# A change to a kernel

A Trainium2 kernel in raw Bass. Each change is traced through the code before it is run; then its result is given, and at the end why.

## The inputs

From the reference program:

~~~python
D_MODEL = 1024
BATCH = 1
SEQ = 1024
DEPTH = 1
DEC_BATCH = 8
DEC_SEQ = 4
PAST_LEN = 1024
PAGE_SIZE = 128
POOL_WIDTH = D_MODEL // 2
POOL_WINDOWS = (2, 4, 8, 16)
POOL_GROUP = POOL_WIDTH // len(POOL_WINDOWS)
POOL_HIST = max(POOL_WINDOWS) - 1
ATTN_WIDTH = D_MODEL - POOL_WIDTH
HEAD_DIM = 64
N_HEADS = ATTN_WIDTH // HEAD_DIM
IDX_HEADS = 4
IDX_DIM = 64
TOPK_MAX = 256
Q_BLOCK = 128
D_FF = 4 * D_MODEL
NORM_EPS = 1e-6
NEG_INF = -1e30
IN_SPLITS = (POOL_WIDTH, ATTN_WIDTH, ATTN_WIDTH, ATTN_WIDTH,
             IDX_HEADS * IDX_DIM, IDX_DIM, IDX_HEADS)
IN_WIDTH = sum(IN_SPLITS)
kernel_name = 'hymba_pool_dsa_hybrid_step'
_drawn_inputs = setup_inputs
def setup_inputs(seed: int = 0) -> dict:
    key = jax.random.key(seed)
    ks = jax.random.split(key, 20)
    n_pages = PAST_LEN // PAGE_SIZE
    n_used = DEC_BATCH * n_pages
    n_pool = (n_used * 5) // 4
    f32 = jnp.float32
    nrm = lambda k, s, sc=1.0: jax.random.normal(k, s, f32) * sc
    page_table = jax.random.permutation(ks[7], n_pool)[:n_used].reshape(DEC_BATCH, n_pages).astype(jnp.int32)
    return {
        'x_prompt': nrm(ks[0], (BATCH, SEQ, D_MODEL)),
        'x_sample': nrm(ks[1], (DEC_BATCH, DEC_SEQ, D_MODEL)),
        'cache_k': nrm(ks[2], (DEPTH, n_pool, PAGE_SIZE, N_HEADS, HEAD_DIM)),
        'cache_v': nrm(ks[3], (DEPTH, n_pool, PAGE_SIZE, N_HEADS, HEAD_DIM)),
        'cache_kidx': nrm(ks[4], (DEPTH, n_pool, PAGE_SIZE, IDX_DIM)),
        'state_pool': nrm(ks[5], (DEPTH, DEC_BATCH, POOL_HIST, POOL_WIDTH)),
        'page_table': page_table,
        'ln1': 1.0 + nrm(ks[8], (DEPTH, D_MODEL), 0.1),
        'w_in': nrm(ks[9], (DEPTH, D_MODEL, IN_WIDTH), D_MODEL ** -0.5),
        'w_pool': nrm(ks[10], (DEPTH, len(POOL_WINDOWS), POOL_GROUP, POOL_GROUP), POOL_GROUP ** -0.5),
        'pool_scale': 1.0 + nrm(ks[11], (DEPTH, POOL_WIDTH), 0.1),
        'w_out': nrm(ks[12], (DEPTH, D_MODEL, D_MODEL), D_MODEL ** -0.5),
        'ln2': 1.0 + nrm(ks[13], (DEPTH, D_MODEL), 0.1),
        'w_ff1': nrm(ks[14], (DEPTH, D_MODEL, D_FF), D_MODEL ** -0.5),
        'w_ff2': nrm(ks[15], (DEPTH, D_FF, D_MODEL), D_FF ** -0.5),
        'ln_f': 1.0 + nrm(ks[16], (D_MODEL,), 0.1),
    }
def setup_inputs(seed=0):
    import zlib
    import numpy as np
    out = dict(_drawn_inputs(seed))
    spreads = {}
    factors = {}
    for name, (base, spread) in spreads.items():
        noise = np.random.default_rng([zlib.crc32(name.encode()), seed]).standard_normal(out[name].shape)
        drawn = base * np.exp(spread * noise) if base else spread * noise
        out[name] = __import__('jax').numpy.asarray(drawn.astype(out[name].dtype))
    for name, factor in factors.items():
        out[name] = (out[name] * factor).astype(out[name].dtype)
    return out
~~~

## The kernel

This version passes the check below. Parts that the changes do not touch are left out, as marked.

~~~python
import concourse.bass as bass
from concourse import mybir
from contextlib import ExitStack
def hymba_pool_dsa_step(nc, x_prompt, x_sample, cache_k, cache_v, cache_kidx, state_pool, page_table,
                        ln1, w_in, w_pool, pool_scale, w_out, ln2, w_ff1, w_ff2, ln_f,
                        y_prompt, y_sample, k_prompt, v_prompt, kidx_prompt, pool_prompt,
                        k_sample, v_sample, kidx_sample, pool_sample):
    F = mybir.dt.float32
    R = mybir.dt.float32r
    I = mybir.dt.int32
    BF = mybir.dt.bfloat16
    U8 = mybir.dt.uint8
    ALU = mybir.AluOpType
    ACT = mybir.ActivationFunctionType
    P = 128
    NP, D = x_prompt.shape[1], x_prompt.shape[2]
    NB, TS = x_sample.shape[0], x_sample.shape[1]
    NS = NB * TS
    T = NP + NS
    KC = D // P
    H, DH = cache_k.shape[3], cache_k.shape[4]
    PAGE = cache_k.shape[2]
    NPG = page_table.shape[1]
    NPOOL = cache_k.shape[1]
    DI = cache_kidx.shape[3]
    AW = H * DH
    PW = state_pool.shape[3]
    HIST = state_pool.shape[2]
    IH = (w_in.shape[2] - PW - 3 * AW - DI) // (DI + 1)
# ... lines 30 to 32 left out
    TOPK = min(256, NP // 4)
    NT = NP // P + 1
    QB = NP // P
    TG = [(0, 384), (384, 384), (768, T - 768)]
    TB = [(0, 4), (4, 8), (8, 9)]
    rows = [P] * (NT - 1) + [NS]
    SK = NPG * PAGE + NS
    G = 2
    BG = NB // G
    PS = 4
    HQ = H * TS
    first_ranked = TOPK // P
# ... lines 45 to 48 left out
    ND = NR - NA
# ... lines 50 to 54 left out
    N_QI, N_KI, N_U, N_V, N_K, N_Q = 0, 2, 3, 3 + C4, 3 + 2 * C4, 3 + 3 * C4
    N_OUT = 3 + 4 * C4
    N_FF = N_OUT + KC
    FG = 4
# ... lines 59 to 72 left out
    kip_o = kidx_prompt[0, 0].rearrange("(t p) d -> p t d", p=P)
    ks_o = k_sample[0].rearrange("b t h d -> (b t) (h d)")
    vs_o = v_sample[0].rearrange("b t h d -> (b t) (h d)")
    kis_o = kidx_sample[0].rearrange("b t d -> (b t) d")
# ... lines 77 to 80 left out
    with ctx:
        base = (nc.sbuf_base + 31) // 32 * 32
        def at(name, off, shape, dt):
            return nc.alloc_sbuf_tensor_at(name, shape, dt, offset=base + off, align_bytes=16)
        A_X = 0
        A_Q = A_X + 2 * KC * T * 4
        A_K = A_Q + C4 * T * 4
        A_V = A_K + C4 * T * 4
        A_M = A_V + NT * AW * 4
        A_T = A_M + (moff[QB] + T) * 4
# ... lines 91 to 105 left out
        qiT = at("qiT", A_Q, [P, 3, T], F)
        qT = at("qT", A_Q, [P, C4, T], F)
        kT = at("kT", A_K, [P, C4, T], F)
        kidx_rows = at("kidx_rows", A_K, [P, NB, NPG, DI], F)
# ... lines 110 to 112 left out
        srel = at("srel", A_V, [P, SK], F)
        zqi = at("zqi", A_V + SK * 4, [P, 2, IH, NB * (NS + TS)], F)
        A_KT = A_V + (SK + 2 * IH * NB * (NS + TS)) * 4
        kidxT = at("kidxT", A_KT, [P, 2, NPG // 2 * PAGE], F)
        qswap = at("qswap", A_KT + NPG * PAGE * 4, [P, IH // 2, NS], F)
        hrow = at("hrow", A_V, [P, NT, D], F)
        score = at("score", A_M, [P, moff[QB] + T], F)
        SO = moff[QB]
        chunk = at("chunk", A_Q, [P, 2, 16 + T], F)
# ... lines 122 to 128 stand in the diff
        A_U = A_R + 2 * NT * P * 4 + (16 + T) * 4
# ... lines 130 to 135 stand in the diff
        assert 3 * (16 + T) * 4 + SK * 2 + P * (QB - 1) * 2 <= C4 * T * 4
        cum = at("cum", A_R + 2 * NT * P * 4, [P, SK], F)
        eq = at("eq", A_U, [P, SK], BF)
        prob = at("prob", A_T, [P, 3, NP], F)
        probT = at("probT", A_T + 3 * NP * 4, [P, 2, NP], F)
        orow = at("orow", A_T + 5 * NP * 4, [P, 2, AW], F)
        PB = BG * AW * 4
        page = [at(f"page{i}", A_T + (KC * T * 4 - PB if i == 0 else PB * (i - 1)), [P, BG, AW], F) for i in range(PS)]
        assert 5 * NP * 4 + 2 * AW * 4 <= KC * T * 4 - PB and (PS - 1) * PB + C4 * NS * 4 <= KC * T * 4 - PB
        sampT = at("sampT", A_T + (PS - 1) * PB, [P, C4, NS], F)
        w_att = at("w_att", A_T, [P, C4, D], F)
        pageT = at("pageT", A_V, [P, 2, BG, C4, PAGE], F)
        assert 2 * PB <= (NT - 1) * AW * 4
        zq = at("zq", A_M, [P, C4, NB, H, TS], F)
# ... lines 150 to 179 left out
        wq = sm("wq", [P, NT, IH])
        ws = sm("ws", [P, 1])
# ... lines 182 to 205 left out
        bank = [ctx.enter_context(nc.psum_tensor(f"bank{b}", [P, 512], F)) for b in range(8)]
        plan, uses = {}, [0] * 8
        def take(name, b):
            plan[name] = (b, uses[b])
            uses[b] += 1
        for i, (a, b_) in enumerate(TB):
            for k in range(KC):
                take(("xT", 1, i, k), k)
        take("hist", 6)
        def plan_proj(n):
            for g in range(3):
                take(("proj", n, g), 3 * (n % 2) + g)
        def plan_rows(n):
            for i in range(3):
                take(("rows", n, i), 6 + i % 2)
# ... lines 221 to 226 stand in the diff
                for j in ranked[pair:pair + 2]:
# ... lines 228 to 239 stand in the diff
            if N_V < n <= N_Q:
                plan_rows(n - 1)
        for c in range(C4):
            for g in range(3):
                take(("pool", c, g), 3 * (c % 2) + g)
        heads = [(j, h) for j in range(QB) for h in range(H)]
        def n_half(j):
            return (P * (j + 1) + 511) // 512
        def plan_qk(i):
            j, h = heads[i]
            for hf in range(n_half(j)):
                take(("qk", i, hf), 2 * (i % 2) + hf)
        def plan_pt(i):
            for hf in range(n_half(heads[i][0])):
# ... lines 254 to 284 left out
        for i, (a, b_) in enumerate(TB):
# ... lines 286 to 291 left out
        for t in range(NT):
            for i in range(2):
                take(("yT", t, i), (2 * t + i) % 6)
        def sem(name):
            return ctx.enter_context(nc.semaphore(name))
        full = [sem(f"bank{b}_full") for b in range(8)]
        free = [sem(f"bank{b}_free") for b in range(8)]
        s_const, s_ident = sem("const_loaded"), sem("ident_made")
        s_x = [sem(f"x_loaded{t}") for t in range(NT)]
        s_sq = sem("squares_summed")
        s_ms = sem("mean_square")
        s_rt = sem("root")
        s_rs = sem("rstd_steps")
        s_xsc = sem("rows_scaled")
        s_hi = sem("norm_high")
# ... lines 307 to 313 stand in the diff
        s_relu = sem("score_relu")
        s_diag = sem("scores_causal")
        s_mask01 = sem("plain_masks")
        s_kl = sem("kidx_loaded")
        s_qsw = sem("queries_swapped")
        s_zqi = sem("zqi_made")
        s_sm = sem("sample_masked")
# ... lines 321 to 346 left out
        s_wqp = sem("head_weights_part")
# ... lines 348 to 357 left out
        def wait_full(eng, name):
            b, u = plan[name]
            eng.wait_ge(full[b], u + 1)
            return bank[b]
        def wait_evac(eng, name):
            b, u = plan[name]
            eng.wait_ge(free[b], u + 1)
        def begin(pe, name):
            b, u = plan[name]
            if u:
                pe.wait_ge(free[b], u)
            return bank[b]
        def fullof(name):
            return full[plan[name][0]]
        def freeof(name):
            return free[plan[name][0]]
        def w_load(sp, n):
            if n >= 2:
                sp.wait_ge(s_wlo, n - 1)
            dst = w_raw[n % 2][:, :].rearrange("p (k n) -> p k n", k=KC)
            if n < N_OUT:
                c0 = in_cols[n]
                w = min(P, w_in.shape[2] - c0)
                sp.dma_start(dst[:, :, 0:w], win[:, :, c0:c0 + w]).then_inc(s_w[n % 2], 16)
            else:
                c0 = P * (n - N_OUT)
                sp.dma_start(dst, wout[:, :, c0:c0 + P]).then_inc(s_w[n % 2], 16)
# ... lines 385 to 391 left out
        def _(sp):
            for t in range(NT):
                src = xp[t] if t < NT - 1 else xs_d
                sp.dma_start(xrow[0:rows[t], t, :], src).then_inc(s_x[t], 16)
# ... lines 396 to 398 left out
            def pages_in(dst, src, b, p, sem_):
                r = sp.value_load(pages[0:1, b * NPG + p:b * NPG + p + 1], min_val=0, max_val=NPOOL - 1)
                sp.dma_start(dst, src[bass.ds(r, 1)].rearrange("o t d -> (o t) d")).then_inc(sem_, 16)
# ... lines 402 to 408 left out
            def unit_load(i):
                src, g, p = (ck, cv)[i // (G * NPG)], i // NPG % G, i % NPG
                if i == 0:
                    sp.wait_ge(s_mask, NR)
                    sp.wait_ge(s_krow[0], 6 * 16)
                    sp.wait_ge(s_krow[1], 4 * 16)
# ... lines 415 to 431 left out
            for t in range(NT):
                src = xp[t] if t < NT - 1 else xs_d
                sp.dma_start(hrow[0:rows[t], t, :], src).then_inc(s_hx[t], 16)
            def up_load(s, i, n0, back):
                n = n0 + i
                sp.wait_ge(s_wlo, n - 1 + 8 * back)
                dst = w_raw[n % 2][:, :].rearrange("p (k n) -> p k n", k=KC)
                sp.dma_start(dst, wf1[s, i]).then_inc(s_w[n % 2], 16)
            def down_load(s, i, n0, back):
                n = n0 + i
                sp.wait_ge(s_wlo, n - 1 + 8 * back)
                dst = w_raw[n % 2][:, :].rearrange("p (k n) -> p k n", k=FG)
                sp.dma_start(dst, wf2[s, i]).then_inc(s_w[n % 2], 16)
# ... lines 445 to 454 left out
            for t in range(NT):
                sp.dma_start(hres[0:rows[t], t, :], h_spill[t, 0:rows[t]]).then_inc(s_yl[t], 16)
            sp.dma_start(lnf_row[:, :], ln_f.rearrange("(a n) -> a n", a=1).broadcast_to([P, D])).then_inc(s_lf, 16)
        @block.gpsimd
        def _(pool):
            def split(n, last_use):
# ... lines 461 to 465 left out
                nc.gpsimd.tensor_tensor(w_lo[n % 2][:, :], w_raw[n % 2][:, :], w_hi[n % 2][:, :].bitcast(F),
                                        ALU.subtract).then_inc(s_wlo, 1)
# ... lines 468 to 491 left out
            for i, j in enumerate(search):
                n = P * (j + 1) if j < QB else SK
                a_, b_ = (n - 2 * TOPK + 1, TOPK - 1) if i < ND else (2 * (n + 1 - 2 * TOPK), 2 * TOPK - n - 1)
                nc.gpsimd.memset(c_a[:, i:i + 1], float(a_)).then_inc(s_cst, 1)
                nc.gpsimd.memset(c_b[:, i:i + 1], float(b_)).then_inc(s_cst, 1)
# ... lines 497 to 503 left out
            nc.gpsimd.memset(w_raw[0][:, :].rearrange("p (k n) -> p k n", k=KC)[:, :, DI + IH:P], 0.0).then_inc(s_kwz, 1)
            pool.wait_ge(s_kwz, 1)
            proj_split(2)
            wait_full(pool, ("xT", 1, 2, KC - 1))
            for j in range(first_ranked):
                nc.gpsimd.memset(score[:, moff[j]:moff[j + 1]], 0.0).then_inc(s_mask01, 1)
            pool.wait_ge(s_mask01, first_ranked)
            for j in range(first_ranked):
                v = score[:, moff[j] + P * j:moff[j + 1]]
# ... lines 513 to 515 left out
            for g in range(3):
                wait_evac(pool, ("proj", 0, g))
                wait_evac(pool, ("proj", 1, g))
            pool.wait_ge(s_qsw, 2 * 16)
            pool.wait_ge(s_zqi, 1)
            zv = zqi[:, :, :, :].rearrange("p v (c u) (b s) -> p v c u b s", u=2, s=NS + TS)
            for u in range(2):
                for half, src in ((u, qiT[:, 0:2, NP:T]), (1 - u, qswap[:, :, :])):
                    r = slice(DI * half, DI * half + DI)
# ... lines 525 to 530 stand in the diff
                last = [x for x in scored if x[0] == j][-1]
                wait_evac(pool, ("score", j, last[1], last[2]))
                v = score[:, moff[j] + P * j:moff[j + 1]]
                nc.gpsimd.affine_select(out=v, in_=v, compare_op=ALU.is_ge, fill=NEG, base=0,
                                        pattern=[[-1, P]], channel_multiplier=1).then_inc(s_diag, 1)
            wait_evac(pool, ("ssum", 2))
            v = score[0:NS, SO + NPG * PAGE:SO + SK].rearrange("r (b t) -> r b t", b=NB)
            nc.gpsimd.affine_select(out=v, in_=v, compare_op=ALU.is_ge, fill=NEG, base=0,
                                    pattern=[[-TS, NB], [-1, TS]], channel_multiplier=1).then_inc(s_sm, 1)
            pool.wait_ge(s_sm, 1)
            nc.gpsimd.affine_select(out=v, in_=v, compare_op=ALU.is_ge, fill=NEG, base=TS - 1,
# ... lines 542 to 547 stand in the diff
                ins.then_inc(s_pw, 1)
                step[0] += 1
            def pool_part(c, i):
                src, es = chunk[:, c % 2, :], ext[:, c]
                cur, ecur = (src, es) if i == 0 else (pwork[(i - 1) % 2][:, :], ew[:, (i - 1) % 2])
                if i == 0:
                    if c == 0:
# ... lines 555 to 560 stand in the diff
                                              src[:, 16 + NP:16 + T].rearrange("p (b t) -> p b t", b=NB)))
                    pool.wait_ge(s_pw, step[0])
                if i <= c:
                    lag = 1 << i
                    dst, edst = pwork[i % 2][:, :], ew[:, i % 2]
                    did(nc.gpsimd.tensor_tensor(dst[:, 16:16 + NP], cur[:, 16:16 + NP], cur[:, 16 - lag:16 - lag + NP], ALU.add))
                    lo = 2 * lag - 1
                    did(nc.gpsimd.tensor_tensor(edst[:, :, lo:HIST + TS], ecur[:, :, lo:HIST + TS],
                                                ecur[:, :, lo - lag:HIST + TS - lag], ALU.add))
                else:
                    did(nc.gpsimd.tensor_tensor(cur[:, 16:32], cur[:, 16:32], rcnt[:, c, :], ALU.mult))
                    did(nc.gpsimd.tensor_copy(cur[:, 16 + NP:16 + T].rearrange("p (b t) -> p b t", b=NB),
                                              ecur[:, :, HIST:HIST + TS]))
                    pool.wait_ge(s_pw, step[0])
                    nc.gpsimd.tensor_tensor(pooled[:, c, :], cur[:, 16:16 + T], pooled[:, c, :],
                                            ALU.subtract).then_inc(s_pooled, 1)
# ... lines 577 to 587 left out
            for c in range(C4):
                for u in range(2):
                    nc.gpsimd.tensor_copy(zq[DH * u:DH * u + DH, c, :, 2 * c + u, :],
                                          qT[DH * u:DH * u + DH, c, NP:T].rearrange("p (b t) -> p b t", b=NB)).then_inc(s_zq, 1)
# ... lines 592 to 596 left out
            def ff_split(n, last_use):
# ... lines 598 to 601 left out
                nc.gpsimd.tensor_tensor(w_lo[n[0] % 2][:, :], w_raw[n[0] % 2][:, :],
                                        w_hi[n[0] % 2][:, :].bitcast(F), ALU.subtract).then_inc(s_wlo, 1)
# ... lines 604 to 634 left out
        def _(act):
# ... lines 636 to 643 left out
            act.dma_start(hist[:, :], state_pool[0].rearrange("b t c -> (b t) c")).then_inc(s_hl, 16)
            act.wait_ge(s_ident, 4)
            nsq, nhi, nrs = [0], [0], [0]
            def norm(ln, src, gain, hi):
                for i, (a, b_) in enumerate(TB):
                    for t in range(a, b_):
                        if ln == 1:
                            act.wait_ge(s_x[t], 16)
                        elif ln == 2:
                            for i_ in range(2):
                                wait_evac(act, ("hrow" if t < NT - 1 else "smp",) + ((t, i_) if t < NT - 1 else (i_,)))
                            act.dma_start(h_spill[t, 0:rows[t]], src[0:rows[t], t, :]).then_inc(s_hst[t], 16)
# ... lines 656 to 661 left out
                        nc.scalar.activation(junk_, src[0:rows[t], t, :], ACT.Square,
                                             accum_out=ssq[0:rows[t], t:t + 1]).then_inc(s_sq, 1)
                        nsq[0] += 1
                    act.wait_ge(s_ms, nrs[0] + 1)
                    nc.scalar.activation(nrm[:, 1, a:b_], nrm[:, 0, a:b_], ACT.Sqrt).then_inc(s_rt, 1)
# ... lines 667 to 670 left out
                for i, (a, b_) in enumerate(TB):
                    n = sum(rows[a:b_])
                    for k in range(KC):
                        ps = wait_full(act, ("xT", ln, i, k))
                        nc.scalar.activation(hi[:, k, P * a:P * a + n], ps[:, 0:n], ACT.Identity,
                                             scale=gain[:, k:k + 1]).then_inc(s_hi, 1)
            def evac(name, dst, src):
                wait_full(act, name)
                nc.scalar.activation(dst, src, ACT.Copy).then_inc(freeof(name), 1)
            def proj_out(n, dst):
                for g, (t0, w) in enumerate(TG):
                    b = plan[("proj", n, g)][0]
                    evac(("proj", n, g), dst[:, t0:t0 + w], bank[b][:, 0:w])
            def rows_out(n, dst):
                for i, (a, b_) in enumerate(TB):
                    b = plan[("rows", n, i)][0]
                    if i < 2:
                        evac(("rows", n, i), dst[:, a:b_, :], bank[b][:, :].rearrange("p (t n) -> p t n", n=P))
                    else:
                        evac(("rows", n, i), dst[0:NS, NT - 1, :], bank[b][0:NS, 0:P])
            norm(1, xrow, g1, xn_hi)
            evac("hist", ext[:, :, :, 0:HIST],
# ... lines 693 to 724 stand in the diff
                evac(name, score[0:NS, SO + 512 * i:SO + 512 * i + w], bank[plan[name][0]][0:NS, 0:w])
            counted = [0]
            def count():
                it = counted[0]
                if it == ROUNDS:
                    return
                counted[0] += 1
# ... lines 732 to 739 left out
            def proj_count(n, dst):
                for g, (t0, w) in enumerate(TG):
                    b = plan[("proj", n, g)][0]
                    if N_U <= n < N_V:
                        c = n - N_U
                        wait_full(act, ("proj", n, g))
                        nc.scalar.activation(pooled[:, c, t0:t0 + w], bank[b][:, 0:w], ACT.Copy, scale=float(2 << c)).then_inc(s_uw, 1)
# ... lines 747 to 749 left out
            def k_rows(c):
                if c >= 2:
                    act.wait_ge(s_krow[c % 2], (64 if c % 2 == 0 else 32))
                elif c == 0:
                    act.wait_ge(s_krow[0], 32)
                    act.wait_ge(s_wq, 1)
                rows_out(N_K + c, krow[:, c % 2])
                for i in range(3):
                    wait_evac(act, ("rows", N_K + c, i))
                act.dma_start(kp_o[:, :, P * c:P * c + P], krow[:, c % 2, 0:NT - 1, :]).then_inc(s_krow[c % 2], 16)
                act.dma_start(ks_o[:, P * c:P * c + P], krow[0:NS, c % 2, NT - 1, :]).then_inc(s_krow[c % 2], 16)
            for c in range(C4):
                if c >= 2:
                    act.wait_ge(s_pooled, c - 1)
                    act.wait_ge(s_ut, c - 1)
                proj_count(N_U + c, chunk[:, c % 2, 16:16 + T])
            for c in range(C4):
                if c >= 2:
# ... lines 768 to 773 stand in the diff
                    act.dma_start(pool_prompt[0, 0], utail[n0:n0 + HIST, :]).then_inc(s_pst, 16)
                    for b in range(NB):
                        r = UT - NS + TS * b
                        act.dma_start(pool_sample[0, b, HIST - TS:HIST, :], utail[r:r + TS, :]).then_inc(s_pst, 16)
                    act.dma_start(pool_sample[0, :, 0:HIST - TS, :], state_pool[0, :, TS:HIST, :]).then_inc(s_pst, 16)
                else:
                    rows_out(N_V + c - 1, vrow[:, :, P * (c - 1):P * c])
            for c in range(C4):
                proj_count(N_K + c, kT[:, c, :])
                if c == 0:
                    rows_out(N_V + C4 - 1, vrow[:, :, P * (C4 - 1):P * C4])
                    for i in range(3):
                        wait_evac(act, ("rows", N_V + C4 - 1, i))
# ... lines 787 to 805 left out
            def pT_out(i):
# ... lines 807 to 813 left out
                hf = name[2]
                w = min(512, P * (j + 1) - 512 * hf)
                evac(name, probT[:, i % 2, 512 * hf:512 * hf + w], bank[plan[name][0]][:, 0:w])
            def o_high(j):
                ps = wait_full(act, ("oT", j))
                nc.scalar.activation(cc_hi[:, C4:KC, P * j:P * j + P], ps[:, :].rearrange("p (c n) -> p c n", n=P),
                                     ACT.Copy).then_inc(s_ohi, 1)
# ... lines 821 to 854 left out
            def soT_out(g):
                name = ("soT", g)
                ps = wait_full(act, name)
                for c in range(C4):
                    for u in range(2):
                        src = ps[:, :].rearrange("p (c j h q) -> p c j h q", c=C4, j=BG, h=H)
                        dst = sampT[DH * u:DH * u + DH, c, BG * TS * g:BG * TS * (g + 1)]
                        nc.scalar.activation(dst.rearrange("p (j q) -> p j q", j=BG),
                                             src[DH * u:DH * u + DH, c, :, 2 * c + u, :], ACT.Copy).then_inc(
# ... lines 864 to 874 left out
            def ff_high(slot, q0, base_, r):
                tiles = [(i, g) for i in range(FG) for g in range(3)]
                for q in range(len(tiles) + 1):
                    if q < len(tiles):
# ... lines 879 to 883 left out
                        nc.scalar.activation(relu[:, q % 3, 0:w], bank[b][:, 0:w], ACT.Relu).then_inc(s_fr, 1)
                    if q >= 1:
                        i, g = tiles[q - 1]
                        b, (t0, w) = 3 * (i % 2) + g, TG[g]
                        act.wait_ge(free[b], ff_base[b] + base_ + i // 2 + 1 + FPS * r)
                        nc.scalar.activation(hid_hi[slot][:, i, t0:t0 + w], relu[:, (q - 1) % 3, 0:w],
                                             ACT.Copy).then_inc(s_fh, 1)
# ... lines 891 to 901 left out
            for t in range(NT):
                act.wait_ge(s_y, t + 1)
                dst = yp_o[t] if t < NT - 1 else ys_o
                act.dma_start(dst, hres[0:rows[t], t, :]).then_inc(s_yo, 16)
            act.wait_ge(s_yo, 16 * NT)
            act.wait_ge(s_store, 2 * 16)
            act.wait_ge(s_pst, (NB + 2) * 16)
            act.wait_ge(s_krow[0], 6 * 16)
            act.wait_ge(s_krow[1], 4 * 16)
        @block.vector
        def _(dve):
            nsq, nrs, nms = [0], [0], [0]
            def norm(ln, src):
                for i, (a, b_) in enumerate(TB):
                    dve.wait_ge(s_sq, nsq[0] + b_)
                    c = slice(a, b_)
                    nc.vector.tensor_scalar(nrm[:, 0, c], ssq[:, c], 1.0 / D, EPS, ALU.mult, ALU.add).then_inc(s_ms, 1)
# ... lines 919 to 930 left out
                    for t in range(a, b_):
# ... lines 932 to 934 left out
                        if ln == 3:
                            if t == 0:
                                dve.wait_ge(s_lf, 16)
                            nc.vector.scalar_tensor_tensor(v, v, nrm[0:rows[t], 4, t:t + 1], lnf_row[0:rows[t], :],
                                                           ALU.mult, ALU.mult).then_inc(s_y, 1)
                        else:
                            nc.vector.tensor_scalar(v, v, nrm[0:rows[t], 4, t:t + 1], None, ALU.mult).then_inc(s_xsc, 1)
                nsq[0] += NT
            def norm_low(ln, gain, hi, lo):
                for i, (a, b_) in enumerate(TB):
                    n = sum(rows[a:b_])
                    for k in range(KC):
                        name = ("xT", ln, i, k)
                        dve.wait_ge(s_hi, (ln - 1) * len(TB) * KC + i * KC + k + 1)
                        nc.vector.scalar_tensor_tensor(lo[:, k, P * a:P * a + n], bank[k][:, 0:n], gain[:, k:k + 1],
                                                       hi[:, k, P * a:P * a + n].bitcast(F), ALU.mult,
                                                       ALU.subtract).then_inc(freeof(name), 1)
            norm(1, xrow)
            dve.wait_ge(s_iota, 1)
            for c in range(C4):
                nc.vector.tensor_scalar(rcnt[:, c, :], count16[:, :], float(2 << c), 1.0 / (2 << c),
                                        ALU.min, ALU.mult).then_inc(s_rc, 1)
            norm_low(1, g1, xn_hi, xn_lo)
            dve.wait_ge(s_rc, C4)
            for c in range(C4):
                nc.vector.reciprocal(rcnt[:, c, :], rcnt[:, c, :]).then_inc(s_rc, 1)
# ... lines 961 to 973 stand in the diff
                dst = score[:, moff[j] + c:moff[j] + c + w]
                if h == 0:
                    ps = wait_full(dve, name)
                    nc.vector.tensor_scalar(dst, ps[:, 0:w], 0.0, wq[:, j, 0:1], ALU.max, ALU.mult).then_inc(freeof(name), 1)
                else:
                    relus += 1
                    dve.wait_ge(s_relu, relus)
# ... lines 981 to 995 stand in the diff
            steps = [0]
            def step(ins):
                ins.then_inc(s_bs, 1)
                steps[0] += 1
            def after(n):
                if steps[0] > n:
                    dve.wait_ge(s_bs, steps[0] - n)
            for i, j in enumerate(search):
# ... lines 1004 to 1015 left out
            for i in range(NR - 1, -1, -1):
                v, r, n = rows_of(search[i])
                step(nc.vector.tensor_scalar(v, v, sgn[0:r, i:i + 1], None, ALU.mult))
                if i == ND:
                    after(0)
                    nc.vector.tensor_scalar(lack[:, :], sgn[:, :], 0.0, None, ALU.mult).then_inc(s_cand, 1)
# ... lines 1022 to 1024 left out
            def search_round(it, last):
# ... lines 1026 to 1039 left out
                nc.vector.scalar_tensor_tensor(delta[:, :], lack[:, :], 0.0 if last else 0.5, bit_f[:, :],
                                               ALU.add, ALU.mult).then_inc(s_bs, 1)
                done(ND + 2)
                nc.vector.tensor_scalar(bit_f[:, :], bit_f[:, :], 0.5, None, ALU.mult).then_inc(s_bs, 1)
# ... lines 1044 to 1075 left out
            dve.wait_ge(s_pst, (NB + 2) * 16)
            def mask(j, part):
# ... lines 1078 to 1094 left out
                if part == 4:
                    nc.vector.tensor_scalar(v, cum[0:r, 0:n], -NEG, NEG, ALU.mult, ALU.add).then_inc(s_mask, 1)
            for part in range(5):
                mask(ranked[0], part)
            for c in range(C4):
                for g, (t0, w) in enumerate(TG):
                    name = ("pool", c, g)
                    dve.wait_ge(s_phi, 3 * c + g + 1)
                    nc.vector.scalar_tensor_tensor(cc_lo[:, c, t0:t0 + w], bank[plan[name][0]][:, 0:w], pscale[:, c:c + 1],
                                                   cc_hi[:, c, t0:t0 + w].bitcast(F), ALU.mult,
                                                   ALU.subtract).then_inc(freeof(name), 1)
            dve.wait_ge(s_mask01, 2 * first_ranked)
            dve.wait_ge(s_krow[0], 6 * 16)
            dve.wait_ge(s_krow[1], 4 * 16)
# ... lines 1109 to 1112 left out
            def logits(i):
# ... lines 1114 to 1123 left out
                for hf in range(n_half(j)):
                    wait_evac(dve, ("qk", i, hf))
                if n_half(j) == 2:
                    nc.vector.tensor_scalar(nmx[:, i % 4:i % 4 + 1], mx[:, i % 4, 0:1], mx[:, i % 4, 1:2], -DH ** -0.5,
                                            ALU.max, ALU.mult).then_inc(s_nm, 1)
                else:
                    nc.vector.tensor_scalar(nmx[:, i % 4:i % 4 + 1], mx[:, i % 4, 0:1], -DH ** -0.5, None,
                                            ALU.mult).then_inc(s_nm, 1)
# ... lines 1132 to 1173 left out
            def s_logits(g):
# ... lines 1175 to 1182 left out
                nc.vector.tensor_scalar(nmx[:, g:g + 1], mx[:, 2 + g, 0:1], -DH ** -0.5, None, ALU.mult).then_inc(s_nm, 1)
            dve.wait_ge(s_store, 2 * 16)
            for g in range(G):
                for p in range(NPG):
                    i = g * NPG + p
                    for j in range(1, BG, 2):
                        name = ("kT", g, p, j)
                        ps = wait_full(dve, name)
                        nc.vector.tensor_copy(pageT[:, i % 2, j], ps[:, :].rearrange("p (c n) -> p c n", n=PAGE)).then_inc(freeof(name), 1)
# ... lines 1192 to 1202 left out
            for g in range(G):
# ... lines 1204 to 1206 left out
                nc.vector.tensor_scalar(sorow[:, :], ps[:, :], rden[:, g, 0:1], None, ALU.mult).then_inc(freeof(("so", g)), 1)
            for t in range(NT):
                dve.wait_ge(s_hx[t], 16)
                for i in range(2):
# ... lines 1211 to 1213 left out
                    nc.vector.tensor_tensor(v, ps[0:rows[t], :], v, ALU.add).then_inc(freeof(name), 1)
                    if t == NT - 1:
                        wait_evac(dve, name)
                        ps = wait_full(dve, ("smp", i))
                        nc.vector.tensor_tensor(v, ps[0:rows[t], :], v, ALU.add).then_inc(freeof(("smp", i)), 1)
            norm(2, hrow)
            norm_low(2, g2, hn_hi, hn_lo)
            def ff_low(slot, q0, base_, r):
                tiles = [(i, g) for i in range(FG) for g in range(3)]
                for q in range(len(tiles) + 1):
                    if q < len(tiles):
# ... lines 1225 to 1227 left out
                        nc.vector.scalar_tensor_tensor(relu[:, q % 3, 0:w], bank[b][:, 0:w], 0.0, relu[:, q % 3, 0:w],
                                                       ALU.max, ALU.mult).then_inc(free[b], 1)
                    if q >= 1:
                        i, g = tiles[q - 1]
                        t0, w = TG[g]
                        dve.wait_ge(s_fh, q0 + q + 3 * FG * r)
                        nc.vector.tensor_tensor(hid_lo[slot][:, i, t0:t0 + w], relu[:, (q - 1) % 3, 0:w],
                                                hid_hi[slot][:, i, t0:t0 + w].bitcast(F), ALU.subtract).then_inc(s_fl, 1)
            def ff_sum(base_, r):
                for m in range(KC):
                    for g, (t0, w) in enumerate(TG):
# ... lines 1239 to 1241 left out
                        nc.vector.tensor_tensor(v, bank[b][:, 0:w], v, ALU.add).then_inc(free[b], 1)
# ... lines 1243 to 1252 left out
            for t in range(NT):
                dve.wait_ge(s_yl[t], 16)
                for i in range(2):
# ... lines 1256 to 1258 left out
                    nc.vector.tensor_tensor(v, ps[0:rows[t], :], v, ALU.add).then_inc(freeof(name), 1)
            norm(3, hres)
        @block.tensor
        def _(pe):
            pe.wait_ge(s_ident, 6 + IH)
            def mm(out, lhsT, rhs, start, stop):
                return nc.tensor.matmul(out, lhsT, rhs, start=start, stop=stop)
            def norm_T(ln, src):
                for i, (a, b_) in enumerate(TB):
                    pe.wait_ge(s_xsc, (ln - 1) * NT + b_)
# ... lines 1269 to 1278 left out
            def proj(n, hi, lo, ln):
# ... lines 1280 to 1282 left out
                for g, (t0, w) in enumerate(TG):
                    if n == 0:
                        wait_evac(pe, ("xT", 1, g, KC - 1))
# ... lines 1286 to 1289 left out
                    last.then_inc(fullof(("proj", n, g)), 1)
            def to_rows(n, src):
                for g in range(3):
                    wait_evac(pe, ("proj", n, g))
                for i, (a, b_) in enumerate(TB):
                    ps = begin(pe, ("rows", n, i))
                    for t in range(a, b_):
                        last = nc.tensor.transpose(ps[0:rows[t], P * (t - a):P * (t - a) + P],
                                                   src[:, P * t:P * t + rows[t]], ident[:, :])
                    last.then_inc(fullof(("rows", n, i)), 1)
            norm_T(1, xrow)
            pe.wait_ge(s_hl, 16)
            ps = begin(pe, "hist")
            for c in range(C4):
                last = nc.tensor.transpose(ps[:, NB * HIST * c:NB * HIST * (c + 1)], hist[:, P * c:P * c + P],
                                           ident[0:NB * HIST, 0:NB * HIST])
            last.then_inc(full[6], 1)
# ... lines 1307 to 1320 stand in the diff
                    last = nc.tensor.transpose(ps[:, PAGE * q:PAGE * q + PAGE],
                                               kidx_rows[:, b, 2 * q:2 * q + 2, :].rearrange("p u d -> p (u d)"),
                                               ident[:, :])
                last.then_inc(fullof(("kidxT", b)), 1)
            pe.wait_ge(s_kl, 16 * NB * NPG)
            pe.wait_ge(s_zqi, 5)
            kidx_T(0)
            for b in range(NB):
                if b + 1 < NB:
                    kidx_T(b + 1)
                wait_evac(pe, ("kidxT", b))
# ... lines 1332 to 1343 stand in the diff
                w = 512 if i < 2 else NS
                ps = begin(pe, ("ssum", i))
                mm(ps[0:NS, 0:w], hsum[:, :], srel[:, 512 * i:512 * i + w], True, True).then_inc(fullof(("ssum", i)), 1)
            def u_rows(c):
                for g in range(3):
                    wait_evac(pe, ("proj", N_U + c, g))
                ps = begin(pe, "utail") if c == 0 else bank[plan["utail"][0]]
                last = nc.tensor.transpose(ps[0:UT, P * c:P * c + P], chunk[:, c % 2, 16 + T - UT:16 + T], ident[:, :])
                last.then_inc(s_ut if c < C4 - 1 else fullof("utail"), 1)
            for n in range(3, N_OUT):
                proj(n, xn_hi, xn_lo, 1)
# ... lines 1355 to 1360 left out
            for c in range(C4):
                pe.wait_ge(s_pooled, c + 1)
                for g, (t0, w) in enumerate(TG):
                    name = ("pool", c, g)
                    ps = begin(pe, name)
                    mm(ps[:, 0:w], wpool[:, c, :], pooled[:, c, t0:t0 + w], True, True).then_inc(fullof(name), 1)
            def qk(i):
                j, h = heads[i]
                r0 = DH * (h % 2)
                for hf in range(n_half(j)):
                    w = min(512, P * (j + 1) - 512 * hf)
                    ps = begin(pe, ("qk", i, hf))
                    mm(ps[:, 0:w], qT[r0:r0 + DH, h // 2, P * j:P * j + P],
                       kT[r0:r0 + DH, h // 2, 512 * hf:512 * hf + w], True, True).then_inc(fullof(("qk", i, hf)), 1)
            def p_T(i):
                j, h = heads[i]
                pe.wait_ge(s_exp, i + 1)
                for hf in range(n_half(j)):
# ... lines 1379 to 1382 left out
                    last.then_inc(fullof(("pT", i, hf)), 1)
            def pv(i):
                j, h = heads[i]
                ps = begin(pe, ("o", j)) if h == 0 else bank[plan[("o", j)][0]]
                for hf in range(n_half(j)):
                    wait_evac(pe, ("pT", i, hf))
# ... lines 1389 to 1391 left out
                if h == H - 1:
                    last.then_inc(fullof(("o", j)), 1)
            def o_T(j):
# ... lines 1395 to 1398 left out
                last.then_inc(fullof(("oT", j)), 1)
            for c in range(C4):
                for g in range(3):
                    wait_evac(pe, ("proj", N_Q + c, g))
            for i in range(3):
                wait_evac(pe, ("rows", N_V + C4 - 1, i))
# ... lines 1405 to 1419 left out
            def page_T(i):
                g, p = i // NPG, i % NPG
                pe.wait_ge(s_pg[i % PS], 16 * BG * (i // PS + 1))
                for j in range(BG):
# ... lines 1424 to 1426 left out
                    last.then_inc(fullof(("kT", g, p, j)), 1)
# ... lines 1428 to 1458 left out
            def sp_T(g):
                pe.wait_ge(s_exp, len(heads) + g + 1)
                for i in range(3):
# ... lines 1462 to 1466 left out
                    last.then_inc(fullof(("spT", g, i)), 1)
# ... lines 1468 to 1584 left out
def kernel(**inputs):
# ... lines 1586 to 1598 left out
    hist, pw = inputs['state_pool'].shape[2:]
# ... lines 1600 to 1607 left out
~~~

## The check

Each version is built for the chip and then run in the instruction-level simulator with its race detector on. The run must end, and the outputs must be finite and agree with the reference within bounds. A version can fail by a data race, a semaphore race, a deadlock, NaN or inf, wrong values, a read of memory that it has not written, or a refusal by the build. The simulator fills memory that was never written with NaN and refuses most reads of bytes that still belong to an earlier tile.

## Change 1, to the kernel above

~~~diff
--- before.py
+++ after.py
@@ -122,7 +122,11 @@
         pwork = [at("pwork0", A_Q + 2 * (16 + T) * 4, [P, 16 + T], F)]
         pooled = at("pooled", A_T, [P, C4, T], F)
         hist = at("hist", A_T, [NB * HIST, PW], F)
-        kid2 = at("kid2", A_T + 3 * T * 4, [P, T], F)
+        RT = P * first_ranked
+        qst = at("qst", A_T, [P, 2, IH, NP - RT], R)
+        kst = at("kst", A_T + 2 * IH * (NP - RT) * 4, [P, NP], R)
+        kirow = at("kirow", A_T + (2 * IH * (NP - RT) + NP) * 4, [P, NT, DI + IH], F)
+        klow = at("klow", A_Q + 3 * T * 4, [P, NP], R)
         A_R = A_T + C4 * T * 4
         krow = at("krow", A_R, [P, 2, NT, P], F)
         pwork.append(at("pwork1", A_R + 2 * NT * P * 4, [P, 16 + T], F))
@@ -130,6 +134,7 @@
         UT = 16 + NS
         utail = at("utail", A_U, [UT, PW], F)
         ew = at("ew", A_U + PW * 4, [P, 2, NB, HIST + TS], F)
+        assert A_T + (2 * IH * (NP - RT) + NP + NT * (DI + IH)) * 4 <= A_U + PW * 4
         assert A_U + PW * 4 + 2 * NB * (HIST + TS) * 4 <= A_T + KC * T * 4
         sjunk = [at("sjunk0", A_Q + 3 * (16 + T) * 4, [P, SK], BF),
                  at("sjunk1", A_Q + 3 * (16 + T) * 4 + SK * 2, [P, P * (QB - 1)], BF)]
@@ -221,6 +226,10 @@
         for n in range(3):
             plan_proj(n)
         plan_rows(N_KI)
+        for b in range(NB):
+            take(("kidxT", b), 3 + b % 4)
+        for i in range(3):
+            take(("ssc", i), i)
         scored = []
         for pair in range(0, len(ranked), 2):
             for h in range(IH):
@@ -228,12 +237,8 @@
                     for hf, c in enumerate(range(0, P * (j + 1), 512)):
                         take(("score", j, h, hf), len(scored) % 6)
                         scored.append((j, h, hf, c, min(512, P * (j + 1) - c)))
-        for b in range(NB):
-            take(("kidxT", b), 3 + b % 4)
         for i in range(3):
-            take(("ssc", i), i)
-        for i in range(3):
-            take(("ssum", i), 3 + i)
+            take(("ssum", i), 6 + i % 2)
         take("utail", 7)
         for n in range(3, N_OUT):
             plan_proj(n)
@@ -307,7 +312,8 @@
         s_w = [sem(f"weights_loaded{s}") for s in range(2)]
         s_whi, s_wlo = sem("weights_high"), sem("weights_low")
         s_kwz = sem("kiwi_padding")
-        s_kid, s_kid_dma = sem("kidx_copied"), sem("kidx_doubled")
+        s_qhi, s_qlo, s_qst = sem("queries_high"), sem("queries_low"), sem("queries_doubled")
+        s_kid, s_klo, s_kid_dma = sem("kidx_high"), sem("kidx_low"), sem("kidx_stacked")
         s_krow = [sem(f"krow_stored{s}") for s in range(2)]
         s_store = sem("stored")
         s_wq, s_ws = sem("head_weights"), sem("sample_weights")
@@ -525,6 +531,15 @@
                     nc.gpsimd.tensor_copy(zv[r, half, :, u, :, 0:TS],
                                           src[r].rearrange("p c (b t) -> p c b t", b=NB)).then_inc(s_zqi, 1)
             pool.wait_ge(s_zqi, 5)
+            pool.wait_ge(s_qhi, 2)
+            pool.wait_ge(s_qlo, 2)
+            for k in range(2):
+                part = qst[:, k].rearrange("p (c u) n -> p c u n", u=2)
+                for u in range(2):
+                    r, o = slice(DI * u, DI * u + DI), slice(DI * (1 - u), DI * (1 - u) + DI)
+                    pool.dma_start(part[o, :, u, :], part[r, :, u, :]).then_inc(s_qst, 16)
+            pool.wait_ge(s_klo, 1)
+            pool.dma_start(kst[DI:2 * DI, :], klow[0:DI, :]).then_inc(s_kid_dma, 16)
             proj_split(3)
             proj_split(4)
             for j in ranked:
@@ -542,6 +557,7 @@
                                     pattern=[[TS, NB], [0, TS]], channel_multiplier=-1).then_inc(s_sm, 1)
             nc.gpsimd.memset(chunk[:, :, 0:16], 0.0).then_inc(s_pad, 1)
             nc.gpsimd.memset(pwork[0][:, 0:16], 0.0).then_inc(s_pad, 1)
+            pool.wait_ge(s_relu, (IH - 1) * len(scored) // IH)
             nc.gpsimd.memset(pwork[1][:, 0:16], 0.0).then_inc(s_pad, 1)
             step = [0]
             def did(ins):
@@ -555,6 +571,7 @@
                         wait_evac(pool, "hist")
                         pool.wait_ge(s_rc, 2 * C4)
                         pool.wait_ge(s_pad, 3)
+                        pool.wait_ge(s_krow[0], 2 * 16)
                     for g in range(3):
                         wait_evac(pool, ("proj", N_U + c, g))
                     did(nc.gpsimd.tensor_copy(ext[:, c, :, HIST:HIST + TS],
@@ -693,32 +710,41 @@
                  bank[6][:, 0:C4 * NB * HIST].rearrange("p (c b t) -> p c b t", c=C4, b=NB))
             proj_out(0, qiT[:, 0, :])
             proj_out(1, qiT[:, 1, :])
+            for g in range(3):
+                wait_evac(act, ("proj", 0, g))
+                wait_evac(act, ("proj", 1, g))
+            wait_full(act, "hist")
+            qh = qst[:, 0].rearrange("p (c u) n -> p c u n", u=2)
+            for u in range(2):
+                r = slice(DI * u, DI * u + DI)
+                nc.scalar.activation(qh[r, :, u, :], qiT[r, 0:2, RT:NP], ACT.Copy).then_inc(s_qhi, 1)
+            wait_full(act, ("xT", 1, 2, KC - 1))
+            act.dma_start(qswap[DI:2 * DI, :, :], qiT[0:DI, 0:2, NP:T]).then_inc(s_qsw, 16)
+            act.dma_start(qswap[0:DI, :, :], qiT[DI:2 * DI, 0:2, NP:T]).then_inc(s_qsw, 16)
             proj_out(2, qiT[:, 2, :])
             for g in range(3):
                 wait_evac(act, ("proj", 2, g))
-            nc.scalar.activation(kid2[0:DI, :], qiT[0:DI, 2, :], ACT.Copy).then_inc(s_kid, 1)
-            act.dma_start(kid2[DI:2 * DI, :], qiT[0:DI, 2, :]).then_inc(s_kid_dma, 16)
-            for g in range(3):
-                wait_evac(act, ("proj", 0, g))
-                wait_evac(act, ("proj", 1, g))
-            wait_full(act, ("xT", 1, 2, KC - 1))
-            act.dma_start(qswap[DI:2 * DI, :, :], qiT[0:DI, 0:2, NP:T]).then_inc(s_qsw, 16)
-            act.dma_start(qswap[0:DI, :, :], qiT[DI:2 * DI, 0:2, NP:T]).then_inc(s_qsw, 16)
-            rows_out(N_KI, krow[:, 0])
+            nc.scalar.activation(kst[0:DI, :], qiT[0:DI, 2, 0:NP], ACT.Copy).then_inc(s_kid, 1)
+            for i, (a, b_) in enumerate(TB):
+                name = ("rows", N_KI, i)
+                if i < 2:
+                    evac(name, kirow[:, a:b_, :], bank[plan[name][0]][:, :].rearrange("p (t n) -> p t n", n=P)[:, :, 0:DI + IH])
+                else:
+                    evac(name, kirow[0:NS, NT - 1, :], bank[plan[name][0]][0:NS, 0:DI + IH])
             for i in range(3):
                 wait_evac(act, ("rows", N_KI, i))
-            act.dma_start(kip_o, krow[:, 0, 0:NT - 1, 0:DI]).then_inc(s_krow[0], 16)
-            act.dma_start(kis_o, krow[0:NS, 0, NT - 1, 0:DI]).then_inc(s_krow[0], 16)
+            act.dma_start(kip_o, kirow[:, 0:NT - 1, 0:DI]).then_inc(s_krow[0], 16)
+            act.dma_start(kis_o, kirow[0:NS, NT - 1, 0:DI]).then_inc(s_krow[0], 16)
             act.wait_ge(s_wq, 1)
             for h in range(IH):
                 act.dma_start(ws[NS * h:NS * h + NS, :], wq[0:NS, NT - 1, h:h + 1]).then_inc(s_ws, 16)
+            for b in range(NB):
+                name = ("kidxT", b)
+                evac(name, kidxT[:, b % 2, :], bank[plan[name][0]][:, :])
             for j, h, hf, c, w in scored:
                 if h > 0:
                     ps = wait_full(act, ("score", j, h, hf))
                     nc.scalar.activation(ps[:, 0:w], ps[:, 0:w], ACT.Relu).then_inc(s_relu, 1)
-            for b in range(NB):
-                name = ("kidxT", b)
-                evac(name, kidxT[:, b % 2, :], bank[plan[name][0]][:, :])
             for i in range(3):
                 w = 512 if i < 2 else NS
                 name = ("ssum", i)
@@ -768,6 +794,7 @@
                     wait_full(act, ("rows", N_V + c - 2, 2))
                 proj_count(N_V + c, vchunk[:, c % 2, :])
                 if c == 0:
+                    act.wait_ge(s_krow[0], 2 * 16)
                     evac("utail", utail[:, :], bank[7][0:UT, :])
                     wait_evac(act, "utail")
                     n0 = UT - NS - HIST
@@ -961,13 +988,31 @@
             dve.wait_ge(s_const, 5 * 16)
             for c in range(C4):
                 nc.vector.tensor_scalar(pscale[:, c:c + 1], pscale[:, c:c + 1], 1.0 / (2 << c), None, ALU.mult).then_inc(s_psc, 1)
+            ql = qst[:, 1].rearrange("p (c u) n -> p c u n", u=2)
+            qh = qst[:, 0].rearrange("p (c u) n -> p c u n", u=2)
+            for u in range(2):
+                r = slice(DI * u, DI * u + DI)
+                dve.wait_ge(s_qhi, u + 1)
+                nc.vector.tensor_tensor(ql[r, :, u, :], qiT[r, 0:2, RT:NP], qh[r, :, u, :].bitcast(F),
+                                        ALU.subtract).then_inc(s_qlo, 1)
+            dve.wait_ge(s_kid, 1)
+            nc.vector.tensor_tensor(klow[0:DI, :], qiT[0:DI, 2, 0:NP], kst[0:DI, :].bitcast(F), ALU.subtract).then_inc(s_klo, 1)
             for i in range(3):
                 wait_evac(dve, ("rows", N_KI, i))
             nc.vector.memset(wq[:, NT - 1, :], 0.0).then_inc(s_wqp, 1)
-            nc.vector.tensor_copy(wq[:, 0:NT - 1, :], krow[:, 0, 0:NT - 1, DI:DI + IH]).then_inc(s_wqp, 1)
+            nc.vector.tensor_copy(wq[:, 0:NT - 1, :], kirow[:, 0:NT - 1, DI:DI + IH]).then_inc(s_wqp, 1)
             dve.wait_ge(s_wqp, 2)
-            nc.vector.tensor_copy(wq[0:NS, NT - 1, :], krow[0:NS, 0, NT - 1, DI:DI + IH]).then_inc(s_wq, 1)
+            nc.vector.tensor_copy(wq[0:NS, NT - 1, :], kirow[0:NS, NT - 1, DI:DI + IH]).then_inc(s_wq, 1)
             dve.wait_ge(s_wq, 1)
+            dve.wait_ge(s_ws, IH * 16)
+            for i in range(3):
+                ps = wait_full(dve, ("ssc", i))
+                if i < 2:
+                    dst = srel[:, 0:NPG * PAGE].rearrange("p (q u t) -> p u q t", u=2, t=PAGE)[:, i]
+                    src = ps[:, :].rearrange("p (q t) -> p q t", t=PAGE)
+                else:
+                    dst, src = srel[:, NPG * PAGE:SK], ps[:, 0:NS]
+                nc.vector.tensor_scalar(dst, src, 0.0, ws[:, 0:1], ALU.max, ALU.mult).then_inc(free[i], 1)
             relus = 0
             for j, h, hf, c, w in scored:
                 name = ("score", j, h, hf)
@@ -981,15 +1026,6 @@
                     wait_evac(dve, ("score", j, h - 1, hf))
                     nc.vector.scalar_tensor_tensor(dst, bank[plan[name][0]][:, 0:w], wq[:, j, h:h + 1], dst,
                                                    ALU.mult, ALU.add).then_inc(freeof(name), 1)
-            dve.wait_ge(s_ws, IH * 16)
-            for i in range(3):
-                ps = wait_full(dve, ("ssc", i))
-                if i < 2:
-                    dst = srel[:, 0:NPG * PAGE].rearrange("p (q u t) -> p u q t", u=2, t=PAGE)[:, i]
-                    src = ps[:, :].rearrange("p (q t) -> p q t", t=PAGE)
-                else:
-                    dst, src = srel[:, NPG * PAGE:SK], ps[:, 0:NS]
-                nc.vector.tensor_scalar(dst, src, 0.0, ws[:, 0:1], ALU.max, ALU.mult).then_inc(free[i], 1)
             dve.wait_ge(s_diag, len(ranked))
             dve.wait_ge(s_sm, 2)
             dve.wait_ge(s_cst, 2 * NR + 3)
@@ -1307,14 +1343,6 @@
             for n in range(3):
                 proj(n, xn_hi, xn_lo, 1)
             to_rows(N_KI, qiT[:, 2, :])
-            pe.wait_ge(s_kid, 1)
-            pe.wait_ge(s_kid_dma, 16)
-            for j, h, hf, c, w in scored:
-                name = ("score", j, h, hf)
-                ps = begin(pe, name)
-                r0 = DI * (h % 2)
-                mm(ps[:, 0:w], qiT[r0:r0 + DI, h // 2, P * j:P * j + P], kid2[r0:r0 + DI, c:c + w], True,
-                   True).then_inc(fullof(name), 1)
             def kidx_T(b):
                 ps = begin(pe, ("kidxT", b))
                 for q in range(NPG // 2):
@@ -1332,12 +1360,21 @@
                 for i in range(3):
                     if b == 0:
                         begin(pe, ("ssc", i))
-                    rhs = kidxT[:, b % 2, :] if i < 2 else kid2[:, NP:T]
+                    rhs = kidxT[:, b % 2, :] if i < 2 else qiT[:, 2, NP:T]
                     w = 512 if i < 2 else NS
                     for h in range(IH):
                         last = mm(bank[i][NS * h:NS * h + NS, 0:w], zqi[:, i % 2, h, NS * b:NS * b + NS], rhs, b == 0, b == NB - 1)
                     if b == NB - 1:
                         last.then_inc(full[i], 1)
+            pe.wait_ge(s_kid, 1)
+            pe.wait_ge(s_kid_dma, 16)
+            pe.wait_ge(s_qst, 4 * 16)
+            for j, h, hf, c, w in scored:
+                name = ("score", j, h, hf)
+                ps = begin(pe, name)
+                t0 = P * j - RT
+                mm(ps[:, 0:w], qst[:, 0, h, t0:t0 + P], kst[:, c:c + w], True, False)
+                mm(ps[:, 0:w], qst[:, 1, h, t0:t0 + P], kst[:, c:c + w], False, True).then_inc(fullof(name), 1)
             for i in range(3):
                 wait_evac(pe, ("ssc", i))
             for i in range(3):
~~~

### Trace

**1. Hunks in order.**
- SBUF: `kid2` goes. `qst`, `kst`, `kirow` come at A_T, and `klow` at A_Q+3·T·4.
- A new assert bounds `kirow`.
- Plan: `kidxT` and `ssc` are taken before the scores. `ssum` moves to banks 6, 7, 6.
- Semaphores: `s_qhi`, `s_qlo`, `s_qst`, `s_klo` are new.
- Pool: four doubling DMAs, one `kst` DMA, a wait on `s_relu`, and a wait on `s_krow[0]`.
- Act: high copies, `kirow` evacuation, `kidxT` before the relus, and a wait before `utail`.
- DVE: low parts; `wq` from `kirow`; `ssc` before the scores.
- PE: sample scores first, then two float32r matmuls per score tile.

**2. Bytes at A_T.** T=1056, NP=1024, RT=256, so NP−RT=768.
- `qst` is 2·4·768·4 = 24576, range 0..24576.
- `kst` is 24576..28672.
- `kirow` is 9·68·4 = 2448, ending at 31120.
- Older names: `hist` 0..2048, `pooled` 0..16896, `krow` 16896..26112, `pwork1` 26112..30400, `utail` 30400..32448, `ew` from 32448.

The assert reads 31120 <= 32448. `ew` is untouched, while every other older name overlaps something new.

**3. Does `qst` destroy `hist` too early?** Act runs `wait_full(act, "hist")` before the first `qh` copy. That full comes from the last PE transpose reading `hist`, so the bytes are dead. DVE's low writes follow `s_qhi`, and the DMAs follow both, so they inherit the order.

**4. Is `pooled` or `krow` written while `qst` and `kst` are read?** Act writes `pooled` after `wait_full(act, ("proj", n, g))` for n=3. PE issues that projection after all scores, and the Trainium skill's tensor-engine page states that matmuls complete in program order. `krow` is written later still, in `k_rows`.

**5. `pwork1`.** `memset(pwork1[:, 0:16])` hits 26112..26176, which is `kst` columns 384..399. The line ahead is `pool.wait_ge(s_relu, (IH - 1) * len(scored) // IH)`, every relu. The list nests head outside tile within a pair, so its last entry has h=3 and its relu follows its matmul. All `kst` reads are then past. The rest of `pwork1` covers `kirow` from 28672 and is first written at i=1. `pool.wait_ge(s_krow[0], 2 * 16)` stands at i=0, so the two store DMAs have landed. DVE's reads of `kirow` precede its score evacuations, on which pool also waits.

**6. `utail` over `kirow` (30400..31120).** `act.wait_ge(s_krow[0], 2 * 16)` precedes the evacuation, and act had waited `s_wq`, set after DVE's last `kirow` read. `s_krow[0]` receives nothing beyond 32 until act's own `k_rows(0)`, so no other increment can meet the value.

**7. `klow` at A_Q+12672..16768.** `qiT` ends at 12672. `pwork0` (8576..12864) overlaps 192 bytes, and `sjunk0` starts at 12864. Readers of `klow`: only the pool DMA counted by `s_kid_dma`, on which PE waits before any score. Pool's `pwork0` work and act's counting follow scores. For the memsets over `qiT`, the last readers are `ssc` matmuls and the low subtractions; both precede the `ssum` evacuation that pool awaits.

**8. PSUM order.** Bank 6: `hist`, rows 0, rows 2, `kidxT` 3, `kidxT` 7, `ssum` 0, `ssum` 2. PE issues `to_rows`, then kidx, scores, ssum: the same order. Bank 7: rows 1, `ssum` 1, `utail`. Banks 0..2: projection 2, `ssc`, scores. Banks 3..5: projection 1, `kidxT`, scores. Each `begin` waits the previous use's free count. `ssum` 2 waits for act's evacuation of `ssum` 0, which act does next in order. Act reads through `bank[plan[name][0]]`, so the new bank is followed.

**9. Does the reordering lock?**
- Pool waits `s_qhi` 2, `s_qlo` 2, then `s_klo` 1.
- `s_klo` needs `s_kid`, act's `proj_out(2)`, and PE `proj(2)`, whose split pool issued earlier.
- PE next waits `s_zqi` 5, already passed by pool.
- Act evacuates rows and waits `s_wq`. DVE gives it after the rows evacuation, without needing a score.
- Act issues the `ws` DMAs, then evacuates `kidxT` b=0..7, matching PE. DVE waits `s_ws` 64, evacuates `ssc`, then takes scores. PE's first score waits for the `ssc` 0 free.

All chains run forward. SP's left-out lines for kidx loading are unseen; no printed edge makes them depend on a score.

**10. `kidxT` halves.** For b=2 act overwrites half 0. `kidx_T(2)` is issued at b=1 after the b=0 matmuls, so its full implies those reads ended. For b=7 the same holds against b=5.

**11. New operand in `ssc` 2.** `qiT[:, 2, NP:T]` replaces the doubled copy, with `zqi[:, 0]`. Rows 64..127 now hold head weights and zero padding. The `zv[r, half, ...]` copies put queries at index 0 only in rows 0..63, and the full `zqi` clear (`s_zqi` 1) lies in omitted lines. The passing version already contracted all 128 rows against those `zqi` rows, with a copy of the keys in the upper half; nonzero values there would have given wrong sums. Padding is finite through the `w_raw[0]` memset. The product is zero.

**12. Are the score values right?** Head h=2c+u lies in partitions 64u.. of `qiT` chunk c, and `qh[r, :, u, :]` writes exactly that slot. The DMAs go from r to the other half of the same head: u=0 to 64..127, u=1 to 0..63, with no overlap. `kst` holds high keys below and low keys above. Matmul one gives q_hi·(k_hi+k_lo), and matmul two adds q_lo times the same. Tile j=2 has t0=0; j=7 has t0=640, ending at 768. Flags True/False then False/True make one group per bank.

**13. Legality.** The DMA page says a float32r destination always casts, and casting is SWDGE only. The five R transfers are all `pool.dma_start`, which fits. Their counts, 4·16 and 16, are waited in full. DVE subtractions have both inputs starting on the same partition, hence one quadrant. N is at most 512. No GpSimd operand is in PSUM.

**14. `kirow` shapes.** i=0: [128,4,68] from the bank sliced `[:, :, 0:DI + IH]`; i=2: [32,68]. The store views are [128,8,64] and [32,64]. `wq` takes 64:68, the former columns.

**15. Weighing.** No fault emerges. The riskiest access is the `pwork1` memset over live `kst`, closed by the full `s_relu` wait. The remaining doubt lies in left-out lines: other early users of A_T, and SP's kidx loads. The forecast is that the version should pass.

Verdict before the run: it passes the check (chance of passing: 83 in 100).

### Result

The version passed the check.

## Why change 1 passed

A near version read memory that it had not written, or went out of bounds:

~~~text
RuntimeError: Attempt to read data for sbuf tensor qst_f_78 (id: 35) accessed memory that's potentially conflicting with
  - qst_76 (line 84, 
~~~

From that version to this one:

~~~diff
--- before.py
+++ after.py
@@ -126,9 +126,6 @@
         qst = at("qst", A_T, [P, 2, IH, NP - RT], R)
         kst = at("kst", A_T + 2 * IH * (NP - RT) * 4, [P, NP], R)
-        qst_f = at("qst_f", A_T, [P, 2, IH, NP - RT], F)
-        kst_f = at("kst_f", A_T + 2 * IH * (NP - RT) * 4, [P, NP], F)
         kirow = at("kirow", A_T + (2 * IH * (NP - RT) + NP) * 4, [P, NT, DI + IH], F)
         klow = at("klow", A_Q + 3 * T * 4, [P, NP], R)
-        klow_f = at("klow_f", A_Q + 3 * T * 4, [P, NP], F)
         A_R = A_T + C4 * T * 4
         krow = at("krow", A_R, [P, 2, NT, P], F)
@@ -535,4 +532,13 @@
                                           src[r].rearrange("p c (b t) -> p c b t", b=NB)).then_inc(s_zqi, 1)
             pool.wait_ge(s_zqi, 5)
+            pool.wait_ge(s_qhi, 2)
+            pool.wait_ge(s_qlo, 2)
+            for k in range(2):
+                part = qst[:, k].rearrange("p (c u) n -> p c u n", u=2)
+                for u in range(2):
+                    r, o = slice(DI * u, DI * u + DI), slice(DI * (1 - u), DI * (1 - u) + DI)
+                    pool.dma_start(part[o, :, u, :], part[r, :, u, :]).then_inc(s_qst, 16)
+            pool.wait_ge(s_klo, 1)
+            pool.dma_start(kst[DI:2 * DI, :], klow[0:DI, :]).then_inc(s_kid_dma, 16)
             proj_split(3)
             proj_split(4)
@@ -720,11 +726,4 @@
                 wait_evac(act, ("proj", 2, g))
             nc.scalar.activation(kst[0:DI, :], qiT[0:DI, 2, 0:NP], ACT.Copy).then_inc(s_kid, 1)
-            act.wait_ge(s_qlo, 2)
-            act.wait_ge(s_qhi, 2)
-            for k in range(2):
-                part = qst_f[:, k].rearrange("p (c u) n -> p c u n", u=2)
-                for u in range(2):
-                    r, o = slice(DI * u, DI * u + DI), slice(DI * (1 - u), DI * (1 - u) + DI)
-                    act.dma_start(part[o, :, u, :], part[r, :, u, :]).then_inc(s_qst, 16)
             for i, (a, b_) in enumerate(TB):
                 name = ("rows", N_KI, i)
@@ -733,6 +732,4 @@
                 else:
                     evac(name, kirow[0:NS, NT - 1, :], bank[plan[name][0]][0:NS, 0:DI + IH])
-            act.wait_ge(s_klo, 1)
-            act.dma_start(kst_f[DI:2 * DI, :], klow_f[0:DI, :]).then_inc(s_kid_dma, 16)
             for i in range(3):
                 wait_evac(act, ("rows", N_KI, i))
~~~

The easiest place to break is the doubling of the rounded operands. `qst`, `kst` and `klow` are float32r. The Trainium skill's DMA page says a float32r destination always casts, and that a cast needs a DMA issued from GpSimd. So copies under these names, as float32r, cannot go on Act's queue.

The near version kept them on Act through float32 names laid over the same bytes: `qst_f`, `kst_f`, `klow_f`. Act and DVE had written the bytes as `qst`, and `act.dma_start(part[o, :, u, :], part[r, :, u, :])` read them as `qst_f`. The message names that pair: a read for `qst_f_78` "potentially conflicting with" `qst_76`. The rule that decides it, reading written bytes through an overlapping tensor name, comes from the message.

Here `part = qst[:, k].rearrange("p (c u) n -> p c u n", u=2)` and `kst[DI:2 * DI, :], klow[0:DI, :]` read each byte under the name that wrote it, and `pool.dma_start` is the queue that may cast. `s_qhi`, `s_qlo` and `s_klo` order these copies after their sources. PE's waits for 4·16 on `s_qst` and 16 on `s_kid_dma` order the matmuls after the copies. Likely the `kst_f`/`klow_f` copy would be refused too; not run.

On a chip. No chip run of this version is shown, and a pass in the simulator leaves that open.

The trace in hindsight. The forecast was right. Step 13 decided the queue question: five float32r transfers, four into `qst` and one into `kst`, all on `pool.dma_start`. Step 12 checked which halves they move. Neither asked whether the bytes are read under the name that wrote them, which is the near version's fault, so that risk closed only implicitly.

Recounted: `kirow` ends at 31120 against 32448; `klow` spans 12672..16768; the `s_relu` wait is 30, all relus of 40 entries. The memset named as riskiest is also ordered by pool's earlier wait on `ssum` 2.

Steps 9, 11 and 15 left SP's kidx loads, the `zqi` clear and other early users of A_T to left-out lines. The simulator pass settles those for the checker only.

To carry over. When a change copies float32r tiles by DMA, check that the issuing queue may cast and that the source is read under the tensor name that wrote it; a float32 alias over the same bytes was refused here.
